# A change to a kernel

A Trainium2 kernel in raw Bass. Each change is traced through the code before it is run; then its result is given, and at the end why.

## The inputs

From the reference program:

~~~python
D_MODEL = 1024
BATCH = 1
SEQ = 512
DEPTH = 1
DEC_BATCH = 8
DEC_SEQ = 1
PAST_LEN = 1024
PAGE_SIZE = 128
POOL_WIDTH = 256
POOL_WINDOWS = (2, 4, 8, 16)
POOL_GROUPS = len(POOL_WINDOWS)
POOL_GROUP_DIM = POOL_WIDTH // POOL_GROUPS
POOL_BUF = max(POOL_WINDOWS) - 1
ATTN_HEADS = 6
HEAD_DIM = 64
ATTN_WIDTH = ATTN_HEADS * HEAD_DIM
DILATED = ((128, 1), (512, 4), (2048, 16))
ATTN_REACH = max(w for w, _ in DILATED)
ATTN_BLOCK = 128
CONV_WIDTH = D_MODEL - POOL_WIDTH - ATTN_WIDTH
CONV_KERNEL = 31
CONV_BUF = CONV_KERNEL - 1
MIX_WIDTH = POOL_WIDTH + ATTN_WIDTH + CONV_WIDTH
IN_PROJ_WIDTH = POOL_WIDTH + 3 * ATTN_WIDTH + 2 * CONV_WIDTH
N_EXPERTS = 32
TOP_K = 4
D_EXPERT = D_MODEL
SWIGLU_ALPHA = 1.702
SWIGLU_LIMIT = 7.0
MOE_BLOCK = 128
DEEPNORM_ALPHA = (2 * DEPTH) ** 0.25
DEEPNORM_BETA = (8 * DEPTH) ** -0.25
LN_EPS = 1e-5
kernel_name = "hymba_pool_dilated_conformer_moe_step"
~~~

The reference program's inputs, by name, type and shape:

~~~text
x_prompt: float32 [1, 512, 1024]
x_sample: float32 [8, 1, 1024]
state_pool: float32 [1, 8, 15, 256]
state_conv: float32 [1, 8, 30, 384]
cache_attn_k: float32 [1, 8, 1024, 6, 64]
cache_attn_v: float32 [1, 8, 1024, 6, 64]
w_in: float32 [1, 1024, 2176]
pool_w: float32 [1, 4, 64, 64]
pool_scale: float32 [1, 256]
conv_w: float32 [1, 31, 384]
conv_b: float32 [1, 384]
conv_ln_g: float32 [1, 384]
conv_ln_b: float32 [1, 384]
w_o: float32 [1, 1024, 1024]
ln1_g: float32 [1, 1024]
ln1_b: float32 [1, 1024]
router_w: float32 [1, 1024, 32]
router_b: float32 [1, 32]
expert_w_in: float32 [1, 32, 1024, 2048]
expert_b_in: float32 [1, 32, 2048]
expert_w_out: float32 [1, 32, 1024, 1024]
expert_b_out: float32 [1, 32, 1024]
ln2_g: float32 [1, 1024]
ln2_b: float32 [1, 1024]
~~~

## The kernel

This version passes the check below. Parts that the changes do not touch are left out, as marked.

~~~python
import math
from contextlib import ExitStack
import numpy as np
import concourse.bass as bass
from concourse import mybir
F32 = mybir.dt.float32
BF16 = mybir.dt.bfloat16
F16 = mybir.dt.float16
I32 = mybir.dt.int32
U32 = mybir.dt.uint32
ALU = mybir.AluOpType
ACT = mybir.ActivationFunctionType
AX = mybir.AxisListType
P = 128
D = 1024
KT = D // P
SEQ = 512
NS = 8
R = SEQ + NS
HALF = R // 2
NT = SEQ // P
# ... lines 22 to 51 left out
LAST_TILES = (4, 0, 1, 2, 3)
# ... lines 53 to 127 left out
SCORED_AT, PROBS_AT, VALUES_AT, SUMS_AT, WO4_AT, TURN4_AT, LOGITS4_AT, RANK4_AT = 0, 4, 6, 8, 10, 13, 15, 18
PART_AT = (3, 5, 9, 13, 14, 17, 19, 22)
REST_AT = 25
WO_ORDER = (0, 1, 5, 6, 7, 2, 3, 4)
NPART = 5
def attention_steps():
    steps = []
    for n in range(NSTEPS + 5):
        if n >= 5 and (n - 5) % (2 * NT) == 2 * NT - 1:
            steps.append(f"pv{(n - 5) // (2 * NT)}")
        steps += [name for name, at in (("scored", SCORED_AT), ("probs", PROBS_AT), ("sa", VALUES_AT), ("sy", SUMS_AT), ("wo4", WO4_AT),
                                        ("x4", TURN4_AT), ("l4", LOGITS4_AT), ("r4", RANK4_AT)) if at == n]
        steps += [f"part{c}" for c in range(2 * NT) if PART_AT[c] == n]
    return steps
STEPS = FIRST_STEPS + attention_steps() + [f"wo{i}" for i in range(NT)]
STEP = {name: i for i, name in enumerate(STEPS)}
def slots():
    at = {name: [("pair", i % 2)] for i, name in enumerate(FIRST_STEPS)}
    for i in range(NH // 2):
        at[f"pv{i}"] = [("pair", 0)]
    half = 0
    for name in STEPS[len(FIRST_STEPS):]:
        if name in ("wo4", "sa"):
            at[name] = [("half", 0), ("half", 1)]
        elif name[:2] not in ("pv", "wo"):
            at[name] = [("half", half)]
            half = 1 - half
    for i in range(NT):
        at[f"wo{i}"] = [("pair", 1 - i % 2)]
    used, table = {}, {}
    for name in STEPS:
        table[name] = [(b, used.get(b, 0)) for b in at[name]]
        for b in at[name]:
            used[b] = used.get(b, 0) + 1
    return table, used
SLOTS, USED = slots()
class Chain:
    def __init__(self, eng, sem, base=0):
        self.eng, self.sem, self.base, self.n = eng, sem, base, 0
    def mark(self, ins):
        self.n += 1
        ins.then_inc(self.sem, 1)
        return self.n
    def wait(self, n=None):
        self.eng.wait_ge(self.sem, self.base + (self.n if n is None else n))
    def do(self, ins):
        self.mark(ins)
        self.wait()
def layer(nc, xT, x_prompt, x_sample, pool_prefix, conv_prefix, state_pool, state_conv, cache_k, cache_v,
          w_in, pool_w, chan, w_o, ln1_g, ln1_b, router_w, router_b, e_in, e_brow, e_out, e_bout,
          ln2_g, ln2_b, consts, lists0, pbias,
          y_prompt, y_sample, p_pool, p_conv, p_k, p_v, s_pool, s_conv, s_k, s_v):
    x1_dram = nc.dram_tensor("x1_rows", [R, D], F32).ap()
    acc_dram = nc.dram_tensor("acc_rows", [R, D], F32).ap()
    q_dram = nc.dram_tensor("sample_queries", [NS, ATTW], F32).ap()
    lists_dram = nc.dram_tensor("list_rows", [GS, NE * MAXQ, 2], F32).ap()
    with ExitStack() as outer:
        def keep(name, shape, dt=F32):
            return outer.enter_context(nc.sbuf_tensor(name, shape, dt))
        def sem(name):
            return outer.enter_context(nc.semaphore(name))
        ring = keep("ring", [P, UNITS, 2048])
        cst = keep("cst", [P, NCONST])
        lists = keep("lists", [P, NE * MAXQ, 2])
        brow = keep("brow", [P, NQ, 2, QC], BF16)
        drow = keep("drow", [P, D], BF16)
        jobs = keep("jobs", [1, 6, NJT], I32)
        count = keep("job_count", [1, 1], I32)
        def C(name, rows=P):
# ... lines 197 to 202 stand in the diff
            src = e_in[bass.ds(e, 1), j] if j < KT else e_out[bass.ds(e, 1), j - KT]
            eng.dma_start(ring[:, j], src.rearrange("o p n -> p (o n)")).then_inc(unit_in[j], 16)
        first_block(nc, locals())
        moe_block(nc, locals())
def first_block(nc, o):
    xT, x_prompt, x_sample, w_in, w_o, cache_k, cache_v, state_pool, state_conv = (
        o[k] for k in "xT x_prompt x_sample w_in w_o cache_k cache_v state_pool state_conv".split())
    ring, lists, lists_in, more_lists_in, jobs, count, brow, drow, C, load_unit = (
        o[k] for k in "ring lists lists_in more_lists_in jobs count brow drow C load_unit".split())
    x1_dram, acc_dram, lists_dram, q_dram = o["x1_dram"], o["acc_dram"], o["lists_dram"], o["q_dram"]
    flat = ring[:, :, :].rearrange("p c n -> p (c n)")
    win = flat[:, 0:KT * PROJ]
    ATTN_IN = POOLW + 3 * ATTW
    wtile = win.rearrange("p (t k n) -> p t k n", k=KT, n=P)
    def tiles_of(lo, hi):
        first = (lo - ATTN_IN) // P if lo >= ATTN_IN else (2 * CONVW + lo) // P
        return slice(first, first + (hi - lo) // P)
    pb = flat[:, 0:NH * SEQ].rearrange("p (h q) -> p h q", h=NH)
    sc0 = NH * SEQ
    sc = flat[:, sc0:sc0 + 2 * SEQ].rearrange("p (u q) -> p u q", u=2)
    pr = flat[:, sc0 + 2 * SEQ:sc0 + 5 * SEQ].rearrange("p (u q) -> p u q", u=3)
    pt0 = sc0 + 5 * SEQ
    assert pt0 <= KT * 2 * CONVW
    pt = flat[:, pt0:pt0 + 2 * NT * SEQ].rearrange("p (u j q) -> p u j q", u=2, j=NT)
    wo0 = pt0 + 2 * NT * SEQ
    hole = KT * PROJ
    def wo(k):
        at = hole if k == NPART - 1 else wo0 + (k if k < NPART - 1 else k - 1) * D
        return flat[:, at:at + D]
    kc0 = 6 * 4096 - NS * 2 * ATTW
    assert wo0 + (KT - 1) * D <= hole and hole + D <= kc0
    kc = flat[:, kc0:].rearrange("p (b t f) -> p b t f", b=NS, t=2)
    vc = kc
    with ExitStack() as ctx:
        def sb(name, shape, dt=F32):
            return ctx.enter_context(nc.sbuf_tensor(name, shape, dt))
        def bsem(name):
            return ctx.enter_context(nc.semaphore(name))
        xt = sb("xt", [P, KT, R])
        late = xt[:, :, :].rearrange("p k r -> p (k r)")
        l1g, l1b = late[:, 0:D], late[:, D:2 * D]
        x1t = late[:, 2 * D:4 * D].rearrange("p (u k r) -> p u k r", u=2, k=KT)
        mix = sb("mix", [P, KT, R])
        scr = mix[:, 2:4, :]
        scr2 = mix[:, 4:6, :]
        prod = mix[:, 2:4, :].rearrange("p a r -> p (a r)")[:, 0:2 * ATTW].rearrange("p (t f) -> p t f", t=2)
        up = sb("up", [P, 2, PBUF + R])
        qkv = sb("qkv", [P, 6 * R + 2 * FF])
        qT = qkv[:, 0:3 * R].rearrange("p (i r) -> p i r", i=3)
        kT = qkv[:, 3 * R:6 * R].rearrange("p (i r) -> p i r", i=3)
        v = qkv[:, 6 * R:6 * R + (NT + 1) * ATTW].rearrange("p (i f) -> p i f", f=ATTW)
        btok = qkv[:, 6 * R:]
        conv = sb("conv", [P, 3 * R + 3 * (CBUF + R) + 3 * R])
        sig = conv[:, 0:3 * R].rearrange("p (i r) -> p i r", i=3)
        u = conv[:, 3 * R:6 * R + 3 * CBUF].rearrange("p (i r) -> p i r", i=3)
        cy = conv[:, 6 * R + 3 * CBUF:9 * R + 3 * CBUF].rearrange("p (i r) -> p i r", i=3)
        rst = u[:, 0, 0:R]
        x1 = conv[:, 0:NT * D].rearrange("p (u n) -> p u n", u=NT)
        qb = flat[:, pt0:pt0 + NS * ATTW].rearrange("p (s f) -> p s f", s=NS)
        ktok = sb("ktok", [P, 2, ATTW])
        row8 = sb("row8", [NS, D])
        ksam, qsam = row8[:, 0:ATTW], row8[:, ATTW:2 * ATTW]
        x1t4 = late[:, 3 * D:3 * D + KT * NS].rearrange("p (k r) -> p k r", k=KT)
        chan = sb("chan_sb", [P, NCHAN])
        pw = sb("pw", [P, 2, P])
        ppre = sb("ppre", [P, 2, NS, PBUF])
        cpre = sb("cpre", [P, 3, NS, CBUF])
        rw = sb("rw", [P, KT, NE])
        rb = sb("rb", [1, NE])
# ... lines 272 to 344 left out
        s_exp = bsem("sample_exp")
        s_neg = bsem("sample_negmax")
        s_prob = bsem("sample_prob")
        qk_done = bsem("qk_done")
        s_max = bsem("row_max")
        exp_done = bsem("exp_done")
        s_recip = bsem("row_recip")
        normed = bsem("normed")
        tr_done = bsem("tr_done")
        pt_done = bsem("pt_done")
        pv_even = bsem("pv_even")
        x1_ready = bsem("x1_ready")
        x1_sent = bsem("x1_sent")
        q_sent = bsem("sample_queries_sent")
        heads_kept = bsem("sample_heads_kept")
        probs_zero = bsem("sample_probs_zero")
        bf_ready = bsem("bf16_constants_ready")
        x1T_done = bsem("x1T_done")
        x1T_ready = bsem("x1T_ready")
        lg_done = bsem("lg_done")
        top_neg = bsem("top_neg")
        top_exp = bsem("top_exp")
        m_ready = bsem("members_ready")
        rank_done = bsem("rank_done")
        counted = bsem("counted")
        ranks_read = bsem("ranks_read")
        split = bsem("bias_split_steps")
        brow_ready = bsem("brow_ready")
        placed_in_lists = bsem("placed_in_lists")
        listed = bsem("listed")
        placed_ready = bsem("placed_ready")
        ordered = bsem("counts_in_order")
        fields_ready = bsem("fields_ready")
        fields_turned = bsem("fields_turned")
        dve = bsem("dve_chain")
        act = bsem("act_chain")
        pool = bsem("pool_chain")
        def stepped(eng, name):
            eng.wait_ge(pe_step, STEP[name] + 1)
        def freed(name, n=0):
            kind, i = SLOTS[name][n][0]
            return pair_free[i] if kind == "pair" else half_free[i]
        def emptied(eng, name):
            for n, (_, nth) in enumerate(SLOTS[name]):
                eng.wait_ge(freed(name, n), nth + 1)
        def rows(i):
            return P if i < NT else NS
        def halves(ap):
            return ap.rearrange("p (h r) -> p h r", h=2)
        block = ctx.enter_context(nc.Block())
        @block.sync
        def _(sp):
            def proj_cols(name, lo, hi):
                sp.dma_start(wtile[:, tiles_of(lo, hi)], w_in[:, lo // P:hi // P]).then_inc(ld[name], 16)
            c0 = POOLW + 3 * ATTW
            sp.dma_start(xt[:, :, 0:HALF], xT[:, :, 0:HALF]).then_inc(ld["xt"], 16)
            proj_cols("gate0", c0 + CONVW, c0 + CONVW + P)
            sp.dma_start(xt[:, :, HALF:], xT[:, :, HALF:]).then_inc(ld["xt2"], 16)
            proj_cols("a0", c0, c0 + P)
            sp.dma_start(chan[:, :], o["chan"]).then_inc(ld["chan"], 16)
            for i in (1, 2):
                proj_cols(f"gate{i}", c0 + CONVW + i * P, c0 + CONVW + (i + 1) * P)
                proj_cols(f"a{i}", c0 + i * P, c0 + (i + 1) * P)
            proj_cols("pool", 0, POOLW)
            proj_cols("k", POOLW + ATTW, POOLW + 2 * ATTW)
            proj_cols("q", POOLW, POOLW + ATTW)
            proj_cols("v", POOLW + 2 * ATTW, POOLW + 3 * ATTW)
            for lo, hi, t, step in ((0, P, 0, 1), (0, 96, 1, 4), (96, P, 1, 16)):
                first = {1: PAST - P, 4: 512, 16: 0}[step]
# ... lines 414 to 419 stand in the diff
            keep_p, keep_c = PBUF, CBUF
            sp.dma_start(o["p_pool"][0, 0], st[0:keep_p, 0:POOLW]).then_inc(stored, 16)
            sp.dma_start(o["s_pool"][0, :, keep_p - 1], st[keep_p:keep_p + NS, 0:POOLW]).then_inc(stored, 16)
            sp.dma_start(o["p_conv"][0, 0], st[0:keep_c, POOLW:]).then_inc(stored, 16)
            sp.dma_start(o["s_conv"][0, :, keep_c - 1], st[keep_c:keep_c + NS, POOLW:]).then_inc(stored, 16)
            emptied(sp, "qs")
            sp.dma_start(q_dram, qsam).then_inc(q_sent, 16)
            sp.wait_ge(q_sent, 16)
            sp.dma_start(qb, q_dram.unsqueeze(0).broadcast_to([P, NS, ATTW])).then_inc(ld["qb"], 16)
            sp.dma_start(flat[:, wo0:wo0 + (NPART - 1) * D].rearrange("p (k n) -> p k n", n=D), w_o[:, 0:NPART - 1]).then_inc(ld["wo"], 16)
            sp.dma_start(wo(NPART - 1), w_o[:, NPART - 1]).then_inc(ld["wo"], 16)
            emptied(sp, "ks")
            sp.dma_start(o["s_k"][0, :, 0].rearrange("b h d -> b (h d)"), ksam).then_inc(k_stored[0], 16)
            def store_v(i):
                emptied(sp, f"v{i}")
                sp.dma_start(o["p_v"][0, 0, i * P:(i + 1) * P].rearrange("r h d -> r (h d)"), v[:, i]
                             ).then_inc(stored, 16)
            def store_k(i):
                emptied(sp, f"kt{i}")
                sp.dma_start(o["p_k"][0, 0, i * P:(i + 1) * P].rearrange("r h d -> r (h d)"), ktok[:, i % 2]
                             ).then_inc(k_stored[i % 2], 16)
            for i in range(NT):
                store_v(i)
                store_k(i)
                if i == 0:
                    sp.wait_ge(conv_out, 1)
                    sp.dma_start(x1, x_prompt[0].rearrange("(i p) n -> p i n", p=P)).then_inc(ld["xr"], 16)
            emptied(sp, f"v{NT}")
            sp.dma_start(o["s_v"][0, :, 0].rearrange("b h d -> b (h d)"), v[0:NS, NT]).then_inc(stored, 16)
            stepped(sp, f"v{NT}")
            sp.wait_ge(scored, 1)
            for lo, hi, t, step in ((0, P, 0, 1), (0, 96, 1, 4), (96, P, 1, 16)):
                first = {1: PAST - P, 4: 512, 16: 0}[step]
                sp.dma_start(vc[lo:hi, :, t, :],
                             cache_v[:, first:first + step * (hi - lo):step, :].rearrange("b p f -> p b f")
                             ).then_inc(ld["vc"], 16)
            sp.dma_start(flat[:, wo0 + (NPART - 1) * D:wo0 + (KT - 1) * D].rearrange("p (k n) -> p k n", n=D), w_o[:, NPART:]
                         ).then_inc(ld["wo2"], 16)
            sp.dma_start(l1g, o["ln1_g"].partition_broadcast(P)).then_inc(ld["l1"], 16)
            sp.dma_start(l1b, o["ln1_b"].partition_broadcast(P)).then_inc(ld["l1"], 16)
            sp.wait_ge(sn_done, 1)
            sp.wait_ge(k_stored[0], 48)
            sp.dma_start(row8[:, :], x_sample[:, 0]).then_inc(ld["xr4"], 16)
            stepped(sp, "sa")
            for j in range(9, UNITS):
                load_unit(sp, 0, j)
            sp.wait_ge(qk_done, nsteps)
            for part in range(3):
                sp.dma_start(qkv[part * NE:(part + 1) * NE, 0:D], o["e_bout"][0]).then_inc(ld["bout"], 16)
            stepped(sp, "pv2")
            sp.wait_ge(exp_done, nsteps)
            sp.wait_ge(normed, nsteps)
            for j in range(4):
                load_unit(sp, 0, j)
            stepped(sp, f"wo{NT - 1}")
            for j in range(4, 9):
                load_unit(sp, 0, j)
            sp.wait_ge(stored, 16 * (NT + 1 + 4))
            sp.wait_ge(copied, 48)
            sp.wait_ge(k_stored[1], 32)
            sp.wait_ge(listed, 16 * TOPK * (NT + 1))
            for c in (0, 2):
                sp.dma_start(lists[c * GS:(c + 1) * GS, 0:NE * JG], lists_dram[:, 0:NE * JG]).then_inc(lists_in, 16)
            for c in range(NQ):
                sp.dma_start(lists[c * GS:(c + 1) * GS, NE * JG:], lists_dram[:, NE * JG:]).then_inc(more_lists_in, 16)
        @block.gpsimd
        def _(gp):
            ch = Chain(gp, pool)
            nc.gpsimd.memset(u[:, :, 0:CBUF], 0.0).then_inc(zeroed, 1)
# ... lines 489 to 514 left out
            def list_rows(i, nth):
# ... lines 516 to 518 left out
                for k in range(TOPK):
                    nc.gpsimd.indirect_dma_start(
                        out=lists_dram.rearrange("s q c -> (s q) c"),
                        out_offset=bass.IndirectOffsetOnAxis(ap=spots[0:rows(i), i, k:k + 1], axis=0),
                        in_=pairs[0:rows(i), i, k], in_offset=None,
# ... lines 524 to 550 left out
        def _(a):
            def small_load(name, dst, src):
                a.dma_start(dst, src).then_inc(ld[name], 16)
# ... lines 554 to 563 left out
            def evac(name, dst, src, scale=1.0, func=ACT.Copy):
                stepped(a, name)
                nc.scalar.activation(dst, src, func, scale=scale).then_inc(freed(name), 1)
            for i in range(3):
                evac(f"gate{i}", halves(sig[:, i]), bank(f"gate{i}")[:, :, 0:HALF], func=ACT.Sigmoid)
            def evac_v(i):
                evac(f"v{i}", v[0:rows(i), i], bank(f"v{i}")[0:rows(i), 0, 0:ATTW])
# ... lines 571 to 616 left out
            def ln1_root(i, nth):
                a.wait_ge(var_ready, nth)
                nc.scalar.activation(mv[0:rows(i), 3:4], mv[0:rows(i), 1:2], ACT.Sqrt).then_inc(rstd_ready, 1)
            def x1_store(i, nth):
                a.wait_ge(x1_ready, nth)
                src = x1[:, i] if i < NT else row8[:, :]
                a.dma_start(x1_dram[i * P:i * P + rows(i)], src).then_inc(x1_sent, 16)
                a.dma_start(acc_dram[i * P:i * P + rows(i)], src).then_inc(x1_sent, 16)
            def top_exps(i, nth):
                m = rows(i)
# ... lines 627 to 688 left out
        def _(pe):
            def begin(name):
                for n, (_, nth) in enumerate(SLOTS[name]):
# ... lines 692 to 753 left out
            def project_v(i):
                b = begin(f"v{i}")
                for k in range(KT):
                    mm = nc.tensor.matmul(b[0:rows(i), 0, 0:ATTW], xt[:, k, i * P:i * P + rows(i)],
# ... lines 758 to 844 left out
            def router_logits(dst, xT_of, x_wait):
                nc.tensor.matmul(dst, C("ones", 1)[:, 0:dst.shape[0]], rb[:, :], start=True, stop=False)
                for k in range(KT):
                    x_wait(k)
                    mm = nc.tensor.matmul(dst, xT_of(k), rw[:, k], start=False, stop=k == KT - 1)
# ... lines 850 to 958 left out
            for j in range(NT + 1):
                mm = nc.tensor.matmul(bS[0][:, (NT + 2) * NE:(NT + 3) * NE], trib[0:rows(j), 1], memb[0:rows(j), j],
                                      start=j == 0, stop=j == NT)
            for j in range(NT + 1):
                mm = nc.tensor.matmul(bS[0][0:NE, (NT + 3) * NE:(NT + 3) * NE + 1], memb[0:rows(j), j],
                                      trib[0:rows(j), 1, 0:1], start=j == 0, stop=j == NT)
# ... lines 965 to 975 left out
        def _(d):
# ... lines 977 to 1023 left out
            def double(lo, i, src, dst, w):
                p = slice(lo, P)
                ch.mark(V.tensor_tensor(dst[p, i, w:SEQ], src[p, i, w:SEQ], src[p, i, 0:SEQ - w], ALU.add))
                ch.do(V.tensor_copy(dst[p, i, 0:w], src[p, i, 0:w]))
# ... lines 1028 to 1107 left out
            def moments1(i):
                m = rows(i)
# ... lines 1110 to 1115 left out
            def normal1(i, nth):
                m = rows(i)
# ... lines 1118 to 1151 left out
            def choose_experts(i, nth, logits):
                m = rows(i)
# ... lines 1154 to 1164 left out
            def weigh(i, nth):
                m = rows(i)
# ... lines 1167 to 1169 left out
            def place_in_lists(i, nth, ranks):
                m = rows(i)
# ... lines 1172 to 1308 left out
                choose_experts(i, i + 2, bS[0][:, 0:NE])
            def listed_after(i):
                weigh(i, i + 2)
                d.wait_ge(rank_done, i + 1)
                place_in_lists(i, i + 2, bS[1][:, i * NE:(i + 1) * NE])
            ln1(0)
            ln1(1)
            ln1(2)
            route(0)
            ln1(3)
            listed_after(0)
            for i in range(1, NT):
                route(i)
                listed_after(i)
            d.wait_ge(counted, 1)
            job_table()
            job_rows()
            ch.wait()
def moe_block(nc, o):
    ring, lists, lists_in, more_lists_in, brow, drow, jobs, count, C, sem, load_unit, unit_in = (
        o[k] for k in "ring lists lists_in more_lists_in brow drow jobs count C sem load_unit unit_in".split())
    x1_dram, acc_dram = o["x1_dram"], o["acc_dram"]
    x1_quarters = x1_dram.rearrange("r (c n) -> (r c) n", n=QC)
    with ExitStack() as ctx:
        def sb(name, shape, dt=F32):
            return ctx.enter_context(nc.sbuf_tensor(name, shape, dt))
        def bsem(name):
            return ctx.enter_context(nc.semaphore(name))
        xq = sb("xq", [P, 2, JG, QC])
        xgT = sb("xgT", [P, JG, KT, GS])
        hid = sb("hid", [P, JG, FT, GS])
        y = sb("y", [P, 2, 2, D])
        gg = sb("gg", [P, JG, QC])
        uu = sb("uu", [P, JG, QC])
        ss = sb("ss", [P, JG, QC])
        chosen = sb("chosen", [P, GS], BF16)
        chosen_down = sb("chosen_down", [P, GS], BF16)
        idx4 = sb("idx4", [P, AHEAD, JG], I32)
        gate4 = sb("gate4", [P, AHEAD, JG])
        row4 = sb("row4", [P, AHEAD, JG], I32)
        l2g = sb("l2g", [P, D])
        l2b = sb("l2b", [P, D])
        fin = sb("fin", [P, NT + 1, D])
        zeros = sb("zeros", [P, 1], BF16)
        bn2 = sb("bn2", [P, 2, 2, 6])
        mv2 = sb("mv2", [P, NT + 1, 5])
        pu = ctx.enter_context(nc.psum_tensor("pu", [P, JG, 2, QC], F32))
        rest = ctx.enter_context(nc.psum_tensor("rest", [P, 3, 512], F32))
        flat = rest[:, :, :].rearrange("p b n -> p (b n)")
        py = flat[:, 0:JG * QC].rearrange("p (j n) -> p j n", n=QC)
        up_done = bsem("up_done")
        down_done = bsem("down_done")
        pu_read = bsem("pu_read")
        g_ready = bsem("gate_in_sbuf")
        sig_done = bsem("sigmoid_done")
        h_ready = bsem("hidden_ready")
        hid_ready = bsem("hidden_turned")
        chosen_ready = bsem("chosen_ready")
        chosen_down_ready = bsem("chosen_down_ready")
        named = bsem("named")
        gathered = bsem("gathered")
        turned = bsem("rows_turned")
        y_done = bsem("y_done")
        y_free = bsem("y_free")
        scattered = bsem("scattered")
        gathers = bsem("gathers_begun")
        xq_zero = bsem("xq_zero")
        xq_half_zero = bsem("xq_half_zero")
        ln2_in = bsem("ln2_in")
# ... lines 1378 to 1389 stand in the diff
            return P if i < NT else NS
        def load_sums(eng, i):
            eng.dma_start(fin[0:rows(i), i], acc_dram[i * P:i * P + rows(i)]).then_inc(acc_in[i], 16)
        def job_count(eng):
            return eng.value_load(count[0:1, 0:1], min_val=NE, max_val=MAXJ)
        block = ctx.enter_context(nc.Block())
        @block.sync
        def _(sp):
            def expert_of(b):
                return sp.value_load(jobs[0:1, 3, bass.ds(b, 1)], min_val=0, max_val=NE - 1)
            first = expert_of(1)
            for k in range(KT):
                sp.wait_ge(up_done, k + 1)
                load_unit(sp, first, k)
            sp.dma_start(l2g[:, :], o["ln2_g"].partition_broadcast(P)).then_inc(ln2_in, 16)
            sp.dma_start(l2b[:, :], o["ln2_b"].partition_broadcast(P)).then_inc(ln2_in, 16)
            last = job_count(sp)
            with sp.Fori(1, MAXJ) as u:
                with sp.If(u + 1 < last):
                    e = expert_of(u + 1)
                    for k in range(KT):
                        sp.wait_ge(up_done, KT * u + k + 1)
                        load_unit(sp, e, k)
                with sp.Else():
                    sp.nop()
                with sp.If(u < last):
                    e = expert_of(u)
                    for q in range(FT // 2):
                        sp.wait_ge(down_done, FT // 2 * u + q + 1)
                        load_unit(sp, e, KT + q)
                with sp.Else():
                    sp.nop()
# ... lines 1422 to 1434 stand in the diff
            def size_of(b):
                return gp.value_load(jobs[0:1, 5, b], min_val=0, max_val=JG)
            def before(b):
                return gp.value_load(jobs[0:1, 4, b], min_val=1, max_val=JG * MAXJ)
            def each_group(groups, f, j=0):
                f(j)
                if j + 1 < JG:
                    with gp.If(groups > j + 1):
                        each_group(groups, f, j + 1)
            def gather(u, groups):
                def rows_of(j):
                    nc.gpsimd.indirect_dma_start(
                        out=xq[:, u % 2, j], out_offset=None, in_=x1_quarters,
                        in_offset=bass.IndirectOffsetOnAxis(ap=idx4[:, u % AHEAD, j:j + 1], axis=0),
                        bounds_check=NQ * R - 1, oob_is_err=False).then_inc(gathered, 16)
                each_group(groups, rows_of)
            def scatter(u, groups):
                def rows_of(j):
                    at = slice(j % NQ * GS, j % NQ * GS + GS)
                    nc.gpsimd.indirect_dma_start(
                        out=acc_dram, out_offset=bass.IndirectOffsetOnAxis(ap=row4[0:GS, u % AHEAD, j:j + 1], axis=0),
                        in_=y[at, u % 2, j // NQ], in_offset=None, compute_op=ALU.add,
                        bounds_check=R - 1, oob_is_err=False).then_inc(scattered, 16)
                each_group(groups, rows_of)
            gp.sem_inc(y_free, 3)
            for u in range(4):
                size = size_of(slice(u, u + 1))
                gp.wait_ge(named, u + 1)
                if u == 0:
                    gp.wait_ge(xq_zero, 1)
                if u == 1:
                    nc.gpsimd.memset(xq[:, 1], 0.0).then_inc(xq_half_zero, 1)
                    gp.wait_ge(xq_half_zero, 1)
                if u >= 1:
                    done = before(slice(u, u + 1))
                    gp.wait_ge(gathered, 16 * done)
                    gp.sem_inc(gathers, 1)
                if u >= 2:
                    gp.wait_ge(turned, u - 1)
                gather(u, size)
            size = size_of(slice(0, 1))
            gp.wait_ge(y_done, 3)
            scatter(0, size)
            last = job_count(gp)
            with gp.Fori(0, -(-MAXJ // AHEAD)) as t:
                def place(i):
                    u = AHEAD * t + i
                    with gp.If(u < last):
                        with gp.If(u + 3 < last):
                            done, size = before(bass.ds(u + 3, 1)), size_of(bass.ds(u + 3, 1))
                            gp.wait_ge(named, u + 4)
                            gp.wait_ge(gathered, 16 * done)
                            gp.wait_ge(turned, u + 2)
                            gp.sem_inc(gathers, 1)
                            gather(i + 3, size)
                        done, size = before(bass.ds(u, 1)), size_of(bass.ds(u, 1))
                        gp.wait_ge(scattered, 16 * done)
                        gp.sem_inc(y_free, 1)
                        gp.wait_ge(y_done, u + 3)
                        gp.sem_inc(gathers, 1)
                        scatter(i, size)
                        if i < AHEAD:
                            place(i + 1)
                place(1)
            done = before(bass.ds(last, 1))
# ... lines 1500 to 1509 stand in the diff
                return slice(c * GS, (c + 1) * GS)
            def each_group(groups, f, j=0):
                if j + 1 < JG:
                    with pe.If(groups > j + 1):
                        each_group(groups, f, j + 1)
                return f(j)
            def up(groups, step):
                def bias(j):
                    for c in range(NQ):
                        nc.tensor.matmul(pu[quarter(c), j], chosen[:, :], brow[:, c],
                                         start=True, stop=False, skip_group_check=True)
                def unit(k, j):
                    w = ring[:, k].rearrange("p (a n) -> p a n", a=2)
                    for c in range(NQ):
                        mm = nc.tensor.matmul(pu[quarter(c), j], xgT[:, j, k], w[:, :, c * QC:(c + 1) * QC],
                                              start=False, stop=k == KT - 1, skip_group_check=True)
                    return mm
                each_group(groups, bias)
                for k in range(KT):
                    pe.wait_ge(unit_in[k], 16 * step)
                    each_group(groups, lambda j: unit(k, j)).then_inc(up_done, 1)
            def down(groups, step):
                def unit(q, j):
                    w = ring[:, KT + q].rearrange("p (f n) -> p f n", f=2)
                    for f in range(2):
                        for c in range(NQ):
                            mm = nc.tensor.matmul(py[quarter(c), j], hid[:, j, 2 * q + f],
                                                  w[:, f, c * QC:(c + 1) * QC],
                                                  start=False, stop=q == FT // 2 - 1 and f == 1, skip_group_check=True)
                    return mm
                for b in range(3):
                    nc.tensor.matmul(rest[:, b, 0:1], brow[:, 0, 0, 0:P], zeros[:, :],
                                     start=True, stop=False, skip_group_check=True)
                pe.wait_ge(chosen_down_ready, step)
                def bias(j):
                    for c in range(NQ):
                        nc.tensor.matmul(py[quarter(c), j], chosen_down[:, :], drow[:, c * QC:(c + 1) * QC],
                                         start=False, stop=False, skip_group_check=True)
                each_group(groups, bias)
                for q in range(FT // 2):
                    pe.wait_ge(unit_in[KT + q], 16 * step - 16)
                    each_group(groups, lambda j: unit(q, j)).then_inc(down_done, 1)
            last = job_count(pe)
            with pe.Fori(0, NWORD) as w:
                word = pe.value_load(jobs[0:1, 0, bass.ds(w, 1)], min_val=0, max_val=8 ** 4 - 1)
                with pe.Fori(0, 3) as i:
                    step = 3 * w + i + 1
                    sizes = word >> (3 * i)
                    with pe.If(step <= last):
                        pe.wait_ge(turned, step)
                        pe.wait_ge(chosen_ready, step)
                        pe.wait_ge(pu_read, step)
                        up((sizes >> 3) & 7, step)
                    with pe.Else():
                        pe.nop()
                    with pe.If(step > 1):
                        with pe.If(step <= last + 1):
                            pe.wait_ge(hid_ready, step)
                            pe.wait_ge(y_done, step)
                            down(sizes & 7, step)
                        with pe.Else():
                            pe.nop()
                    with pe.Else():
                        pe.nop()
        @block.scalar
        def _(a):
            def sigmoid(u):
                a.wait_ge(g_ready, u + 1)
                nc.scalar.activation(ss[:, :, :], gg[:, :, :], ACT.Sigmoid, scale=SW_ALPHA).then_inc(sig_done, 1)
# ... lines 1579 to 1610 left out
            def ln2_root(n):
                i = LAST_TILES[n]
                a.wait_ge(var2, n + 1)
                nc.scalar.activation(mv2[0:rows(i), i, 3:4], mv2[0:rows(i), i, 1:2], ACT.Sqrt).then_inc(rstd2, 1)
            for n in range(NT + 2):
                if n <= NT:
                    ln2_root(n)
                if n >= 1:
                    i = LAST_TILES[n - 1]
                    m = rows(i)
                    a.wait_ge(shift2, n)
                    nc.scalar.activation(fin[0:m, i], fin[0:m, i], ACT.Identity, bias=mv2[0:m, i, 4:5],
                                         scale=mv2[0:m, i, 2:3]).then_inc(normed2, 1)
        @block.vector
        def _(d):
# ... lines 1626 to 1641 left out
            d.sem_inc(hid_ready, 1)
            d.sem_inc(chosen_down_ready, 1)
            d.sem_inc(pu_read, 1)
            d.sem_inc(down_done, FT // 2)
            ch.mark(V.memset(zeros[:, :], 0.0))
            d.wait_ge(lists_in, 16 * NQ)
            name_rows(ch, 0, 0)
            choose(0)
            ch.mark(V.memset(pu[:, :, :, :], 0.0))
            ch.mark(V.memset(py, 0.0))
            d.wait_ge(more_lists_in, 16 * NQ)
            for u in (1, 2):
                name_rows(ch, u, d.value_load(jobs[0:1, 2, u:u + 1], min_val=0, max_val=NE * MAXN - 1))
            turn_rows(0, through(slice(1, 2)))
            ch.wait()
            base, per_job = ch.n, 3
            last = job_count(d)
            with d.Fori(0, MAXJ // 2) as t:
                for half in range(2):
                    u = 2 * t + half
                    with d.If(u < last):
                        at = Chain(d, dve, base + per_job * u)
                        packed = d.value_load(jobs[0:1, 1, bass.ds(u, 1)], min_val=0, max_val=NE * NE * MAXN - 1)
                        e = (packed >> 7) & (NE - 1)
                        here = d.value_load(jobs[0:1, 3, bass.ds(u, 1)], min_val=0, max_val=NE - 1)
                        groups = through(bass.ds(u + 2, 1))
                        d.wait_ge(up_done, KT * u + KT)
                        V.tensor_scalar(gg[:, :, :], pu[:, :, 0], SW_LIMIT, None, ALU.min).then_inc(g_ready, 1)
                        d.wait_ge(hid_ready, u + 1)
                        V.tensor_scalar(uu[:, :, :], pu[:, :, 1], SW_LIMIT, -SW_LIMIT, ALU.min, ALU.max
                                        ).then_inc(pu_read, 1)
                        choose(e)
                        turn_rows(1 - half, groups)
                        d.wait_ge(y_free, u + 1)
                        name_rows(at, u + 3, packed & (NE * MAXN - 1))
                        d.wait_ge(pu_read, u + 2)
                        d.wait_ge(g_ready, u + 1)
                        at.do(V.scalar_tensor_tensor(uu[:, :, :], uu[:, :, :], 1.0, gg[:, :, :], ALU.add, ALU.mult))
                        d.wait_ge(sig_done, u + 1)
                        V.tensor_tensor(uu[:, :, :], uu[:, :, :], ss[:, :, :], ALU.mult).then_inc(h_ready, 1)
                        d.wait_ge(h_ready, u + 1)
                        d.wait_ge(down_done, FT // 2 * u + FT // 2)
                        V.tensor_copy(chosen_down[:, :], C("id32")[:, bass.ds(here, 1)].broadcast_to([P, GS])
                                      ).then_inc(chosen_down_ready, 1)
                        V.transpose(hid[:, :, :, :].rearrange("p j f s -> p (j f s)"),
                                    uu[:, :, :].rearrange("p j n -> p (j n)")).then_inc(hid_ready, 1)
                        assert at.n == per_job, at.n
                    with d.Else():
                        d.nop()
            fc = Chain(d, sem("ln2_chain"))
            d.wait_ge(ln2_in, 32)
            def moments(n):
                i = LAST_TILES[n]
                m = rows(i)
                d.wait_ge(acc_in[i], 16)
                for h in range(2):
                    fc.mark(V.bn_stats(bn2[0:m, n % 2, h], fin[0:m, i, h * 512:(h + 1) * 512]))
                fc.wait()
                fc.do(V.bn_aggr(mv2[0:m, i, 0:2], bn2[0:m, n % 2].rearrange("p h s -> p (h s)")))
                V.tensor_scalar(mv2[0:m, i, 1:2], mv2[0:m, i, 1:2], EPS / ALPHA_N ** 2, None, ALU.add).then_inc(var2, 1)
            def shift(n):
                i = LAST_TILES[n]
                m = rows(i)
                d.wait_ge(rstd2, n + 1)
                fc.do(V.reciprocal(mv2[0:m, i, 2:3], mv2[0:m, i, 3:4]))
                V.scalar_tensor_tensor(mv2[0:m, i, 4:5], mv2[0:m, i, 0:1], -1.0, mv2[0:m, i, 2:3], ALU.mult, ALU.mult
                                       ).then_inc(shift2, 1)
            def scale(n):
                i = LAST_TILES[n]
# ... lines 1711 to 1716 stand in the diff
                if 1 <= n <= NT + 1:
# ... lines 1718 to 1726 stand in the diff
    g = {k: np.asarray(a) for k, a in inputs.items()}
    def tiles(a, n):
        return np.ascontiguousarray(np.swapaxes(a.reshape(n, P, *a.shape[1:]), 0, 1))
    x = np.concatenate([g["x_prompt"][0], g["x_sample"][:, 0]], 0)
    blocks = np.zeros((P, 2, P), np.float32)
    for i in range(2 * 2):
        lo = (i % 2) * HD
        blocks[lo:lo + HD, i // 2, lo:lo + HD] = g["pool_w"][0, i]
    per_channel = [tiles(g["conv_w"][0].T, 3).reshape(P, -1)] + [
        tiles(g[k][0], n) for k, n in (("conv_b", 3), ("conv_ln_g", 3), ("conv_ln_b", 3), ("pool_scale", 2))]
    return {
        "xT": tiles(x.T, KT),
        "x_prompt": g["x_prompt"], "x_sample": g["x_sample"],
        "pool_prefix": tiles(np.transpose(g["state_pool"][0], (2, 0, 1)), 2),
        "conv_prefix": tiles(np.transpose(g["state_conv"][0], (2, 0, 1)), 3),
        "state_pool": g["state_pool"], "state_conv": g["state_conv"],
        "cache_k": g["cache_attn_k"].reshape(NS, PAST, ATTW), "cache_v": g["cache_attn_v"].reshape(NS, PAST, ATTW),
        "w_in": tiles(g["w_in"][0], KT).reshape(P, KT, PROJ // P, P).swapaxes(1, 2), "pool_w": blocks, "chan": np.concatenate(per_channel, 1), "w_o": tiles(g["w_o"][0], KT)[:, list(WO_ORDER)],
        "ln1_g": g["ln1_g"][0], "ln1_b": g["ln1_b"][0],
        "router_w": tiles(g["router_w"][0], KT), "router_b": g["router_b"],
        "e_in": np.ascontiguousarray(np.swapaxes(g["expert_w_in"][0].reshape(NE, NQ, KT, GS, 2 * FF), 1, 2)
                                     ).reshape(NE, KT, P, 2 * FF), "e_brow": g["expert_b_in"][0],
        "e_out": np.ascontiguousarray(np.transpose(g["expert_w_out"][0].reshape(NE, NQ, FT // 2, 2, GS, D),
                                                   (0, 2, 1, 4, 3, 5))).reshape(NE, FT // 2, P, 2 * D),
        "e_bout": g["expert_b_out"],
        "ln2_g": g["ln2_g"][0], "ln2_b": g["ln2_b"][0],
        "consts": constants(), "lists0": empty_lists(), "pbias": prompt_bias(),
    }
def kernel(**inputs):
    import concourse.bacc as bacc
    from concourse.bass_utils import run_bass_kernel_spmd
    nc = bacc.Bacc("TRN2", target_bir_lowering=False, num_devices=1)
    arrays, args = {}, []
    for name, a in lay_out(inputs).items():
        a = np.ascontiguousarray(a)
        arrays[f"in_{name}"] = a
        args.append(nc.dram_tensor(f"in_{name}", a.shape, mybir.dt.from_np(a.dtype), kind="ExternalInput").ap())
    for i, shape in enumerate(_OUTS):
        args.append(nc.dram_tensor(f"out_{i}", shape, F32, kind="ExternalOutput").ap())
    layer(nc, *args)
    r = run_bass_kernel_spmd(nc, [arrays], core_ids=[0])
    return tuple(r.results[0][f"out_{i}"] for i in range(len(_OUTS)))
~~~

## The check

Each version is built for the chip and then run in the instruction-level simulator with its race detector on. The run must end, and the outputs must be finite and agree with the reference within bounds. A version can fail by a data race, a semaphore race, a deadlock, NaN or inf, wrong values, a read of memory that it has not written, or a refusal by the build. The simulator fills memory that was never written with NaN and refuses most reads of bytes that still belong to an earlier tile.

## Change 1, to the kernel above

~~~diff
--- before.py
+++ after.py
@@ -197,6 +197,7 @@
             lo, hi = CONST[name]
             return cst[0:rows, lo:hi]
         unit_in = [sem(f"unit_in{u}") for u in range(UNITS)]
+        beta_in_y = sem("beta_in_y")
         lists_in = sem("lists_in")
         more_lists_in = sem("more_lists_in")
         def load_unit(eng, e, j):
@@ -414,6 +415,8 @@
                 sp.dma_start(kc[lo:hi, :, t, :],
                              cache_k[:, first:first + step * (hi - lo):step, :].rearrange("b p f -> p b f")
                              ).then_inc(ld["kc"], 16)
+            sp.dma_start(o["y_prompt"][0, 0:2 * P], o["ln2_b"].partition_broadcast(2 * P)).then_inc(o["beta_in_y"], 16)
+            sp.dma_start(o["y_sample"][:, 0], o["ln2_b"].partition_broadcast(NS)).then_inc(o["beta_in_y"], 16)
             stepped(sp, "a2")
             sp.dma_start(pb, o["pbias"]).then_inc(ld["pb"], 16)
             emptied(sp, "states")
@@ -1378,12 +1381,11 @@
         sums_done = bsem("sums_done")
         acc_in = [bsem(f"acc_in{i}") for i in range(NT + 1)]
         scaled2 = bsem("scaled2")
+        beta_added = bsem("beta_added")
         shift2 = bsem("ln2_shift_ready")
         normed2 = bsem("ln2_normed")
         var2 = bsem("ln2_var_ready")
         rstd2 = bsem("ln2_rstd_ready")
-        y_ready = bsem("y_ready")
-        last_ready = bsem("last_tile_ready")
         y_out = bsem("y_out")
         dve = bsem("dve_chain2")
         def rows(i):
@@ -1422,13 +1424,9 @@
             sp.wait_ge(sums_done, 1)
             for i in LAST_TILES:
                 load_sums(sp, i)
-            for n, i in enumerate(LAST_TILES):
-                if n < NT:
-                    sp.wait_ge(y_ready, n + 1)
-                else:
-                    sp.wait_ge(last_ready, 1)
-                dst = o["y_prompt"][0, i * P:(i + 1) * P] if i < NT else o["y_sample"][:, 0]
-                sp.dma_start(dst, fin[0:rows(i), i]).then_inc(y_out, 16)
+            for n, i in enumerate(LAST_TILES[3:]):
+                sp.wait_ge(beta_added, n + 1)
+                sp.dma_start(o["y_prompt"][0, i * P:(i + 1) * P], fin[:, i]).then_inc(y_out, 16)
             sp.wait_ge(y_out, 16 * (NT + 1))
         @block.gpsimd
         def _(gp):
@@ -1500,10 +1498,11 @@
             gp.wait_ge(gathered, 16 * done)
             gp.wait_ge(scattered, 16 * done)
             gp.sem_inc(sums_done, 1)
-            for n, i in enumerate(LAST_TILES[:-1]):
-                m = rows(i)
+            gp.wait_ge(o["beta_in_y"], 32)
+            for n, i in enumerate(LAST_TILES[0:3]):
                 gp.wait_ge(scaled2, n + 1)
-                nc.gpsimd.tensor_tensor(fin[0:m, i], fin[0:m, i], l2b[0:m], ALU.add).then_inc(y_ready, 1)
+                dst = o["y_prompt"][0, i * P:(i + 1) * P] if i < NT else o["y_sample"][:, 0]
+                gp.dma_start(dst, fin[0:rows(i), i], accum_op=ALU.add).then_inc(y_out, 16)
         @block.tensor
         def _(pe):
             def quarter(c):
@@ -1711,6 +1710,9 @@
                 m = rows(i)
                 d.wait_ge(normed2, n + 1)
                 V.tensor_tensor(fin[0:m, i], fin[0:m, i], l2g[0:m], ALU.mult).then_inc(scaled2, 1)
+                if n >= 3:
+                    d.wait_ge(scaled2, n + 1)
+                    V.tensor_tensor(fin[0:m, i], fin[0:m, i], l2b[0:m], ALU.add).then_inc(beta_added, 1)
             for n in range(NT + 3):
                 if n <= NT:
                     moments(n)
@@ -1718,9 +1720,6 @@
                     shift(n - 1)
                 if n >= 2:
                     scale(n - 2)
-            i = LAST_TILES[NT]
-            d.wait_ge(scaled2, NT + 1)
-            V.tensor_tensor(fin[0:rows(i), i], fin[0:rows(i), i], l2b[0:rows(i)], ALU.add).then_inc(last_ready, 1)
 _OUTS = [(1, SEQ, D), (NS, 1, D), (1, 1, PBUF, POOLW), (1, 1, CBUF, CONVW), (1, 1, SEQ, NH, HD), (1, 1, SEQ, NH, HD),
          (1, NS, PBUF, POOLW), (1, NS, CBUF, CONVW), (1, NS, 1, NH, HD), (1, NS, 1, NH, HD)]
 def lay_out(inputs):
~~~

### Trace

1. The diff, in order.
 - `layer` gains the outer semaphore `beta_in_y`.
 - The first block's sync queue gains two DRAM-to-DRAM loads of `ln2_b`: into `y_prompt[0, 0:256]` and `y_sample[:, 0]`, each +16 on `beta_in_y`.
 - In `moe_block`, `beta_added` is created; `y_ready` and `last_ready` go.
 - The sync tail now stores only `LAST_TILES[3:]` after `beta_added`.
 - The gpsimd tail replaces five-tile `tensor_tensor` work (four tiles) with three accumulating DMAs into the outputs, each +16 on `y_out`.
 - `scale(n)` on the vector engine adds `l2b` itself for `n >= 3`.
 - The vector tail for the last tile is removed.

2. Names. `beta_in_y` is bound in `layer` before `first_block(nc, locals())` and `moe_block(nc, locals())`, so `o["beta_in_y"]` resolves in both. `y_prompt`, `y_sample` and `ln2_b` are parameters of `layer`, also in `locals()`. In the printed lines, every use of `y_ready` and `last_ready` sits in a removed hunk. The semaphore count changes by 1+1-2 = 0 in total, with one more held during the first block; the printed names there are short of the 256 on the core, of which some are reserved, although lines 272 to 344 are left out.

3. Shapes of the preload. `"ln2_b": g["ln2_b"][0]` is a row of 1024. `partition_broadcast(2 * P)` gives 256 repeats of 1024, against `y_prompt[0, 0:256]`, which is [256, 1024] because `_OUTS[0]` is (1, 512, 1024). `partition_broadcast(NS)` gives [8, 1024] against `y_sample[:, 0]`, [8, 1024]. Could 256 exceed a partition limit? Both sides are DRAM, where the 128 limit of SBUF does not apply. The helper itself is not printed, so a small build risk remains. The source repeats with step 0, while the destination names each element once. The Trainium skill's DMA page permits a repeated source and objects only to a repeated destination. Descriptor counts are also small: 256 rows of 4 KiB over 16 engines, 8 rows over 8.

4. Which bytes are covered? `LAST_TILES = (4, 0, 1, 2, 3)`, so `LAST_TILES[0:3]` is 4, 0, 1.
 - Tile 4: `y_sample[:, 0]`, source `fin[0:8, 4]`.
 - Tile 0: rows 0 to 127, source `fin[0:128, 0]`.
 - Tile 1: rows 128 to 255, source `fin[0:128, 1]`.
 The preload covers rows 0 to 255 and all sample rows: exactly the accumulate targets. Plain stores take `LAST_TILES[3:]`, tiles 2 and 3: rows 256 to 383 and 384 to 511. All 520 rows are written, and no row takes both an accumulate and a plain tail store.

5. Does the accumulate read a landed beta? The accumulate reads its destination and writes it later, so the preload must be complete. `gp.wait_ge(o["beta_in_y"], 32)` precedes all three. The semaphore gets 16+16 = 32 in the whole program. Sharing one semaphore between two DMAs in flight is dangerous for a partial value, but 32 needs every increment of both. No wait at 16 exists. DRAM starting as NaN is therefore overwritten before the add.

6. Can `beta_in_y` fail to arrive? The two DMAs stand after the `kc` loop and before `stepped(sp, "a2")`, at the indentation of the queue's body, so each is issued once. They depend on no compute and read only an input. The only new wait on them is on gpsimd in the final tail. No cycle goes through them. They occupy no SBUF, so no tensor's lifetime across the two blocks is involved.

7. Is `fin` finished when gpsimd's DMA reads it? The vector engine does `V.tensor_tensor(... l2g ... ALU.mult).then_inc(scaled2, 1)`.
 - n = 0, tile 4: `scaled2` becomes 1, gpsimd waits 1.
 - n = 1, tile 0: 2 against 2.
 - n = 2, tile 1: 3 against 3.
 For these n the `if n >= 3` branch is not taken, so nothing writes `fin[:, 4]`, `fin[:, 0]` or `fin[:, 1]` afterwards. The stored value is beta + scaled row: beta enters once. Had the vector engine also added `l2b` for n = 2 it would be doubled, and the threshold 3 matches the slice `[0:3]`.

8. The vector-added tiles.
 - n = 3, tile 2: the multiply raises `scaled2` to 4; `d.wait_ge(scaled2, n + 1)` waits 4; the add raises `beta_added` to 1.
 - n = 4, tile 3: `scaled2` 5, wait 5, `beta_added` 2.
 The Trainium skill's VectorE page says the DRAIN does not make a same-engine read-after-write safe; here the wait supplies it. `l2b` is loaded with `l2g` on `ln2_in`, and `d.wait_ge(ln2_in, 32)` is the full total and precedes `moments`. Both inputs are fp32 SBUF tensors starting at partition 0.

9. The sync tail. `enumerate(LAST_TILES[3:])` gives (0, 2) and (1, 3), waiting for `beta_added` 1 and 2. These match step 8, and `fin[:, i]` is full 128 rows for both. The add's completion orders the read.

10. The removed waits. `y_ready` and `last_ready` had ordered only the tail stores after the beta adds. The new queues use `scaled2` and `beta_added` in that role. Gpsimd no longer writes `fin`, so the earlier exchange between gpsimd and the stores is void.

11. The closing count. `sp.wait_ge(y_out, 16 * (NT + 1))` waits 80. Gpsimd gives 3 × 16 = 48, sync gives 2 × 16 = 32, total 80. Could mixed increments satisfy it early? 80 is the full sum, so all five are needed, whichever order they land in. `y_out` has no other wait.

12. Legality. Per-element accumulation during a DMA belongs to the gpsimd path, per the Trainium skill's DMA page, and `gp.dma_start(..., accum_op=ALU.add)` is issued there with fp32 on both sides. Source rows are 1024 elements contiguous. The three destinations are disjoint, so no accumulate meets another on the same bytes. Whether `accum_op` is the builder's keyword is not shown by the printed lines; the scatter uses `compute_op` on the indirect form.

13. Progress at the end. The vector engine's `scale` waits only on `normed2` and its own `scaled2`; the scalar engine waits on `shift2`. Neither waits on gpsimd after `sums_done`. Gpsimd increments `sums_done` before the new wait, so the sync loads of `fin` are not held back. The order of waits is acyclic.

14. Weighing. No fault was found; what remains is interface risk in `partition_broadcast(256)` and the `accum_op` keyword. The riskiest new access is the accumulate into `y_prompt` rows 0 to 255, closed by `gp.wait_ge(o["beta_in_y"], 32)` together with `gp.wait_ge(scaled2, n + 1)`. The forecast is a pass.

Verdict before the run: it passes the check (chance of passing: 88 in 100).

### Result

The version failed with a semaphore race.

~~~text
SemaphoreRace: SP (I-2555) increments semaphore 235:y_out from 48 to 64 and is not ordered after Pool (I-5603)'s wait for it >= 48, which can be met by Pool (I-3735) (incremented it to 16), Pool (I-3737) (incremented it to 32), Pool (I-3739) (incremented it to 48) and also by Pool (I-3737) (incremented it to 32), Pool (I-3739) (incremented it to 48) and this update: on hardware the wait may pass after either.
~~~

## Trying a fix

The message concerns `y_out`, which two queues now raise. The change's `gp.dma_start(..., accum_op=ALU.add).then_inc(y_out, 16)` brings it to 16, 32 and 48 through Pool; `sp.dma_start(...)` adds 16 for each of tiles 2 and 3. Pool I-5603 waits for 48, exactly Pool's own total. No printed Pool line does so, so that wait is likely added by the build. An SP store is ordered neither after that wait nor after all three Pool increments, so it can replace one and let the wait pass with an accumulate unfinished. Step 11's claim of no other wait on `y_out` is false. A repair can count Pool's accumulates apart from SP's stores and still let sync wait for all five. A Pool-only semaphore does both without delaying the stores.

~~~diff
--- before.py
+++ after.py
@@ -1388,4 +1388,5 @@
         rstd2 = bsem("ln2_rstd_ready")
         y_out = bsem("y_out")
+        y_summed = bsem("y_summed")
         dve = bsem("dve_chain2")
         def rows(i):
@@ -1428,5 +1429,6 @@
                 sp.wait_ge(beta_added, n + 1)
                 sp.dma_start(o["y_prompt"][0, i * P:(i + 1) * P], fin[:, i]).then_inc(y_out, 16)
-            sp.wait_ge(y_out, 16 * (NT + 1))
+            sp.wait_ge(y_out, 16 * len(LAST_TILES[3:]))
+            sp.wait_ge(y_summed, 16 * len(LAST_TILES[0:3]))
         @block.gpsimd
         def _(gp):
@@ -1503,5 +1505,5 @@
                 gp.wait_ge(scaled2, n + 1)
                 dst = o["y_prompt"][0, i * P:(i + 1) * P] if i < NT else o["y_sample"][:, 0]
-                gp.dma_start(dst, fin[0:rows(i), i], accum_op=ALU.add).then_inc(y_out, 16)
+                gp.dma_start(dst, fin[0:rows(i), i], accum_op=ALU.add).then_inc(y_summed, 16)
         @block.tensor
         def _(pe):
~~~

Pool alone raises `y_summed`, to 48, and SP alone raises `y_out`, to 32. Every wait at those totals needs all its own increments, and no SP increment can stand in for an accumulate. The ordering on `fin` and on the preload is unchanged. One more semaphore is held in the second block, after the first block's have been released, so space is likely enough. A later fault hidden by this one remains possible, but a pass is expected. Chance of passing: 90 in 100.

The patched version passed the check.

The run confirms that splitting the counts removes the race. The patch cures it: sync still waits for all five transfers, 32 on `y_out` and 48 on `y_summed`, so no overlap and no part of the change is given up, at the cost of one semaphore. That the build added Pool's wait remains a guess at what is not printed. The patched version was not run on a chip.

## Why change 1 failed

An increment that a wait for at least a count did not count, and that can stand in for one that it counted, is safe only when it is ordered after that wait or after the increments that the wait counted. Before the change sync alone raised `y_out`, so Pool had no share in it.

On a chip the early pass is possible: the Trainium skill's DMA page says transfers sharing a semaphore can fill each other's count. Sync still required all 80, so wrong outputs are not shown.

The trace in hindsight. Step 11 went wrong. It asked whether mixed increments could satisfy the sync wait early, correctly found that 80 is the full sum, then asserted "`y_out` has no other wait". That holds for the printed source lines, but the built program also had a wait on Pool. The trace did not test what either queue's partial total, 48 for gpsimd or 32 for sync, would mean to a waiter on that queue. The forecast of a pass in step 14 was wrong for the same reason.

The printed diff showed the warning: the change put unordered gpsimd and sync DMAs on a semaphore that had belonged to sync. Step 5 stated the danger of a shared semaphore at a partial value, but for `beta_in_y` only; step 11 did not carry it over to `y_out`.

Step 1 also calls the removed gpsimd loop "five-tile" and then four; `LAST_TILES[:-1]` is four tiles. The interface doubts of steps 3, 12 and 14 did not materialise: the version built and reached the simulator. The beta coverage of step 4, the count of 32 in step 5 and the `scaled2` counts of steps 7 and 8 agree with the code, and those lines stand unchanged in the patched version, which passed.

To carry over. When a change moves some DMAs to another queue, check whether their completion semaphore is now incremented by two unordered queues, and test each queue's partial total as well as the final sum. A full-sum wait does not by itself make another waiter's partial total safe; the built program may hold a wait for one queue's share.
